# Bidirectional gated recurrence, convolution and mixture-of-experts encoder layer

A Trainium2 kernel in Tile, and a series of changes to it. Each change is traced through the code, then its result is given.

The input is transposed into the pair `xh`, `xl`, and each weight block of the projections and branches is split the same way so that `mm3` forms each product from three matmuls. Work is a list of steps: `run` splits the weights for step `n + 2`, issues the deferred closures in `later`, issues or holds the matmuls of step `n`, and resumes the generators in `tasks` from fixed step numbers on. The generators `factors` and `head` compute the recurrence from the `hgrn` pool, which `hg_ctx.close()` frees before `routing` and `chunks_b` take the space. The branches, the output projection, the router and the experts follow. Inside the `manual_schedule` blocks the named engines keep the order of the code, while the framework adds the waits between engines and for slots.

## The inputs

The reference program's inputs, by name, type and shape:

~~~text
x: float32 [1, 256, 1024]
w_in: float32 [1, 1024, 6144]
conv_w: float32 [1, 3, 512]
p_a: float32 [1, 512, 1024]
hgrn_lb_logits: float32 [2, 2, 512]
hgrn_norm_w: float32 [1, 512]
p_b: float32 [1, 512, 1024]
w_o: float32 [1, 1024, 1024]
ln1_g: float32 [1, 1024]
ln1_b: float32 [1, 1024]
w_router: float32 [1, 1024, 32]
b_router: float32 [1, 32]
w1: float32 [1, 32, 1024, 2048]
b1: float32 [1, 32, 2048]
w2: float32 [1, 32, 1024, 1024]
b2: float32 [1, 32, 1024]
ln2_g: float32 [1, 1024]
ln2_b: float32 [1, 1024]
~~~

## The kernel

This version passes the check below. Parts that the changes do not touch are left out, as marked.

~~~python
from contextlib import ExitStack
import concourse.bass as bass
import concourse.tile as tile
from concourse import mybir
from concourse._compat import with_exitstack
from concourse.bass import ds
from concourse.masks import make_identity
F32 = mybir.dt.float32
BF16 = mybir.dt.bfloat16
I32 = mybir.dt.int32
U32 = mybir.dt.uint32
F32R = mybir.dt.float32r
AF = mybir.ActivationFunctionType
OP = mybir.AluOpType
AX = mybir.AxisListType
P = 128
T = 256
NT = T // P
DM = 1024
NK = DM // P
CONV = 512
NH = 4
CH = 32
NCH = T // CH
NE = 32
TOPK = 4
DFF = 1024
CAP = 64
OFF = 1024.0
AHEAD = 400
NA, NB, NC_, ND = 4, 8, 4, 3
DN_ALPHA = 2.0 ** 0.25
LIMIT = 7.0
SW_ALPHA = 1.702
LN_EPS = 1e-5
RMS_EPS = 1e-6
@with_exitstack
def encoder(ctx: ExitStack, tc: tile.TileContext, x, w_in, conv_w, p_a, lbl, norm_w, p_b, w_o, ln1_g, ln1_b,
# ... lines 39 to 44 left out
    mm = nc.tensor.matmul
    H2 = 2 * P
    const = ctx.enter_context(tc.tile_pool(name="const", bufs=1))
    psum = ctx.enter_context(tc.tile_pool(name="psum", bufs=4, space=bass.MemoryType.PSUM))
    chunks_a = ctx.enter_context(tc.tile_pool(name="chunks_a", bufs=NA, side="right"))
    mix_ctx = ExitStack()
    m1 = mix_ctx.enter_context(tc.tile_pool(name="operands", bufs=1))
    sp = mix_ctx.enter_context(tc.tile_pool(name="split", bufs=3))
    m2_ctx = ExitStack()
    mp = m2_ctx.enter_context(tc.tile_pool(name="mixer", bufs=1))
    hg_ctx = ExitStack()
    hp = hg_ctx.enter_context(tc.tile_pool(name="hgrn", bufs=1, side="right"))
    def bank(tag, name):
        return psum.tile([P, 512], F32, name=name, tag=tag)
    def rows_chunk(src, k, pool=chunks_a, cuts=1):
        ck = pool.tile([P, 2048], F32, name="ck")
        if k == 1:
            nc.sync.dma_start(ck, src)
            return ck
        v, src = ck.rearrange("p (k f) -> p k f", k=k), src.rearrange("(k p) f -> p k f", p=P)
        for i in range(cuts):
            ks = slice(i * k // cuts, (i + 1) * k // cuts)
            nc.sync.dma_start(v[:, ks], src[:, ks])
        return v
    xs = const.tile([P, NT, DM], F32, name="xs")
    nc.sync.dma_start(xs[:, 0, :], x[0:P, :])
    nc.sync.dma_start(xs[:, 1, :], x[P:T, :])
    xh = m1.tile([P, NK, T], F32R, name="xh", tag="xh")
    xl = m1.tile([P, NK, T], F32R, name="xl", tag="xl")
    yah = m1.tile([P, 4, T], F32R, name="yah", tag="yah")
    yal = m1.tile([P, 4, T], F32R, name="yal", tag="yal")
    ybh = m1.tile([P, 4, T], F32R, name="ybh", tag="ybh")
    ybl = m1.tile([P, 4, T], F32R, name="ybl", tag="ybl")
    NR = 64
    rows = mp.tile([NR, P], F32, name="rows")
# ... lines 80 to 86 left out
    ident = const.tile([P, P], F32, name="ident")
    make_identity(nc, ident)
    mhalf = const.tile([P, 2], F32, name="mhalf")
    nc.vector.memset(mhalf, -0.5)
    for kk in range(NK // 2):
        tp = bank("b" if kk % 2 else "a", "tp")
        tv = tp.rearrange("p (k t) -> p k t", k=2)
        for k2 in range(2):
            for tt in range(NT):
                k = 2 * kk + k2
                nc.tensor.transpose(tv[:, k2, tt * P:(tt + 1) * P], xs[:, tt, k * P:(k + 1) * P], ident)
        ks = slice(2 * kk, 2 * kk + 2)
        nc.scalar.copy(xh[:, ks, :], tv)
        nc.vector.tensor_tensor(xl[:, ks, :], tv, xh[:, ks, :], op=OP.subtract)
    seg = mp.tile([P, 2 * T], F32, name="seg")
    nc.vector.memset(seg, 1.0)
    nc.vector.memset(seg.rearrange("p (c t) -> p c t", t=CH)[:, :, 0:1], 0.0)
    smask_f = mp.tile([P, 2, NT, CH], F32, name="smask_f")
# ... lines 105 to 111 left out
    smask = mp.tile([P, 2, NT, CH], U32, name="smask")
    nc.vector.tensor_copy(smask, smask_f)
    tri = const.tile([P, P], BF16, name="tri")
# ... lines 115 to 119 left out
    ones_sq = const.tile([P, P], BF16, name="ones_sq")
    nc.vector.memset(ones_sq, 1.0)
    iota_e = const.tile([P, NE], F32, name="iota_e")
    nc.gpsimd.iota(iota_e, pattern=[[1, NE]], base=0, channel_multiplier=0, allow_small_or_imprecise_dtypes=True)
    iota_s = const.tile([P, CAP], F32, name="iota_s")
    nc.gpsimd.iota(iota_s, pattern=[[1, CAP]], base=-int(OFF), channel_multiplier=0,
                   allow_small_or_imprecise_dtypes=True)
    ones_row = const.tile([1, P], F32, name="ones_row")
    nc.vector.memset(ones_row, 1.0)
    stack = const.tile([P, NE], F32, name="stack")
# ... lines 130 to 132 left out
    sel = const.tile([96, NE], BF16, name="sel")
# ... lines 134 to 136 left out
    cols = const.tile([P, NR], F32, name="cols")
# ... lines 138 to 142 left out
    lmax = mp.tile([P, 2, NH], F32, name="lmax")
    nc.vector.tensor_max(lmax, lg4[:, :, 0], lg4[:, :, 1])
    lex = mp.tile([P, 2, 2, NH], F32, name="lex")
# ... lines 146 to 148 left out
    lsum = mp.tile([P, 2, NH], F32, name="lsum")
    nc.vector.tensor_add(lsum, lex[:, :, 0], lex[:, :, 1])
    nc.vector.reciprocal(lsum, lsum)
    lb = mp.tile([P, 2, NH], F32, name="lb")
    nc.vector.tensor_mul(lb, lex[:, :, 0], lsum)
    oml = mp.tile([P, 2, NH], F32, name="oml")
    nc.vector.tensor_scalar(oml, lb, -1.0, 1.0, op0=OP.mult, op1=OP.add)
    def mm3(dst, st, mv, start, stop):
        for i, (a, b) in enumerate(((0, 0), (0, 1), (1, 0))):
            mm(dst, st[a], mv[b], start=start and i == 0, stop=stop and i == 2, skip_group_check=True)
    def two_parts(hi, lo, src, eng):
        nc.scalar.copy(hi, src)
        eng.tensor_tensor(lo, src, hi, op=OP.subtract)
    qT = mp.tile([P, NH, T], F32, name="qT", tag="qT")
    gwT = mp.tile([P, NH, T], F32, name="gwT")
    sg = mp.tile([P, 4, 2, 2, T], F32, name="sg")
    vm = hp.tile([P, NT, 2, 4, P], F32, name="vm")
    nc.gpsimd.memset(vm, 0.0)
    dgs = []
    for i in range(2):
        dg = hp.tile([P, NT, P], F32, name=f"dg{i}")
        nc.gpsimd.memset(dg, 0.0)
        dgs.append(dg)
    mxh = mxl = None
    op_, held = [], []
    steps = []
    later = []
    def add_step(src, shape, products, after=None, tiles=None):
        steps.append((src, shape, products, after, tiles))
    parts = {}
    def split(n):
        src, shape, _, _, tiles = steps[n]
        src = src()
        if tiles:
            hi, lo = tiles()
        else:
            hi = sp.tile([P] + shape, F32R, name="hi")
            lo = sp.tile([P] + shape, F32R, name="lo")
        nc.scalar.copy(hi, src)
        (nc.gpsimd if n % 4 == 3 else nc.vector).tensor_tensor(lo, src, hi, op=OP.subtract)
        parts[n] = (hi, lo)
    tasks = []
    def run(first, last):
        for n in range(first, last):
            if n + 2 < len(steps):
                split(n + 2)
            todo, later[:] = later[:], []
            for f in todo:
                f()
            _, _, products, after, _ = steps[n]
            w = parts.pop(n)
            for i in range(2):
                products(w, i)
                if i and after:
                    later.append(after)
                for t in list(tasks):
                    if n + i / 2 >= t[0] and next(t[1], "end") == "end":
                        tasks.remove(t)
    def project(c0, after, natural=False):
        state = {}
        def half(h):
            def src():
                if h == 0:
                    state["ck"] = rows_chunk(w_in[:, c0:c0 + H2], NK, cuts=2 if c0 == 1536 else 1)
                return state["ck"][:, h * 4:h * 4 + 4, :]
            def products(w, i):
                if h == 0 and i == 0:
                    state["ps"] = bank("a", "pj").rearrange("p (i f) -> p i f", i=2)
                pv = state["ps"]
                s = slice(i * P, (i + 1) * P)
                for k4 in range(4):
                    k = h * 4 + k4
                    st, sp_ = h == 0 and i == 0 and k4 == 0, k == NK - 1
                    if natural:
                        mm3(pv[:, i, :], (xh[:, k, s], xl[:, k, s]), (w[0][:, k4, :], w[1][:, k4, :]), st, sp_)
                    else:
                        mm3(pv[:, i, :], (w[0][:, k4, s], w[1][:, k4, s]), (xh[:, k, :], xl[:, k, :]), st, sp_)
            return src, products
        for h in range(2):
            src, products = half(h)
            add_step(src, [4, H2], products, (lambda: after(state["ps"])) if h else None)
    sig, vs, fac = {}, {}, {}
    def got_q(p):
        def f(ps):
            hs = slice(2 * p, 2 * p + 2)
            nc.scalar.activation(qT[:, hs, :], ps, AF.Sigmoid)
            later.append(lambda: nc.vector.tensor_mul(qT[:, hs, :], qT[:, hs, :], ps))
        return f
    def got_f(p, d):
        def f(ps):
            if d == 0:
                sig[p] = hp.tile([P, 2, 2, T], F32, name="s", tag="s", bufs=3)
            nc.scalar.activation(sig[p][:, d], ps, AF.Sigmoid)
        return f
    def got_i(p):
        def f(ps):
            vs[p] = hp.tile([P, NT, 2, P], F32, name="v", bufs=2)
            nc.vector.tensor_copy(vs[p], ps.rearrange("p n (h e) -> p n h e", h=2))
        return f
    def factors(p):
        s = sig[p]
        for d in range(2):
            for h2 in range(2):
                h = 2 * p + h2
                nc.vector.tensor_scalar(s[:, d, h2], s[:, d, h2], oml[:, d, h:h + 1], lb[:, d, h:h + 1], op0=OP.mult,
                                        op1=OP.add)
        yield
        lf = hp.tile([P, 2, 2, T], F32, name="lf")
        nc.scalar.activation(lf, s, AF.Ln)
        kk = hp.tile([P, 2, 2, T], F32, name="kk")
        nc.gpsimd.tensor_scalar(kk, s, -1.0, 1.0, op0=OP.mult, op1=OP.add)
        yield
        b = hp.tile([P, 2, 2 * T], F32, name="b")
        lff = lf.rearrange("p d h t -> p d (h t)")
        nc.vector.tensor_tensor_scan(b[:, 0, :], seg, lff[:, 0, :], 0.0, op0=OP.mult, op1=OP.add)
        nc.vector.tensor_tensor_scan(b[:, 1, ::-1], seg, lff[:, 1, ::-1], 0.0, op0=OP.mult, op1=OP.add)
        yield
        p0, nchk = b.ap[0], 2 * NCH
        b4 = b.rearrange("p d (c t) -> p d c t", t=CH)
        bref = bass.AP(tensor=b.tensor, offset=b.offset + CH // 2 - 1, ap=[p0, [2 * T + 1, 2], [CH, nchk], [0, CH]])
        blast = bass.AP(tensor=b.tensor, offset=b.offset + CH - 1, ap=[p0, [2 * T - CH + 1, 2], [CH, nchk], [0, CH]])
        qt = hp.tile([P, 2, 2, T], F32, name="qt")
        kt = hp.tile([P, 2, 2, T], F32, name="kt")
        kd = hp.tile([P, 2, 2, T], F32, name="kd")
        flat = lambda z: z.rearrange("p d h t -> p (d h t)")
        four = lambda z: z.rearrange("p d h (c t) -> p d (h c) t", t=CH)
        xx = hp.tile([P, 2, 2, T], F32, name="xx", tag="s", bufs=3)
        nc.vector.tensor_tensor(four(xx), b4, bref, op=OP.subtract)
        nc.gpsimd.tensor_tensor(four(kd), blast, b4, op=OP.subtract)
        yield
        qb = qT[:, None, 2 * p:2 * p + 2, :].to_broadcast([P, 2, 2, T])
        nc.scalar.activation(flat(qt), flat(xx), AF.Exp)
        yield
        nc.scalar.activation(flat(kt), flat(xx), AF.Exp, scale=-1.0)
        nc.vector.tensor_mul(qt, qt, qb)
        yield
        nc.scalar.activation(flat(kd), flat(kd), AF.Exp)
        nc.vector.tensor_mul(kt, kt, kk)
        yield
        eb, qp = lf, xx
        nc.scalar.activation(flat(eb), b.rearrange("p d t -> p (d t)"), AF.Exp)
        nc.gpsimd.tensor_tensor(kd, kd, kk, op=OP.mult)
        yield
        nc.gpsimd.tensor_tensor(qp, eb, qb, op=OP.mult)
        for c4 in range(4):
            r = slice(c4 * CH, (c4 + 1) * CH)
            nc.vector.tensor_copy(vm[r, :, :, c4, :], vs[p][r])
        fac[p] = (qt, kt, kd, qp, eb)
        yield
    def head(h):
# ... lines 299 to 302 left out
        for d in range(2):
            for tt in range(NT):
                for c4 in range(4):
                    sl = slice(tt * P + c4 * CH, tt * P + (c4 + 1) * CH)
                    mm(sc[c4 * CH:(c4 + 1) * CH, d, tt, :], kt[:, d, h2, sl], qt[:, d, h2, sl], start=True, stop=True)
        ktp = bank("b", "ktp")
# ... lines 309 to 312 left out
        cf = hp.tile([P, 2, NT, CH], F32, name="cf", bufs=2)
        nc.gpsimd.memset(cf, 0.0)
        yield
        kn = hp.tile([P, 2, NT, P], F32, name="kn", bufs=2)
        nc.scalar.copy(kn, kv4)
        nc.vector.copy_predicated(cf, smask, sc)
        for c4 in range(4):
            r = slice(c4 * CH, (c4 + 1) * CH)
            nc.vector.tensor_add(dg[r, :, r], cf[r, 0], cf[r, 1])
        yield
        S = hp.tile([P, 2, NCH, P], F32, name="S")
        for i in range(2):
            kvp = []
            for d in range(2):
                tt = i if d == 0 else 1 - i
                kvp.append(bank("b", "kvp").rearrange("p (c e) -> p c e", c=4))
                mm(kvp[d], kn[:, d, tt, :], vm[:, tt, h2, :, :], start=True, stop=True)
            yield
            for n in range(4 * i, min(4 * i + 4, NCH - 1)):
                for d in range(2):
                    step = 1 if d == 0 else -1
                    c = (0 if d == 0 else NCH - 1) + step * n
                    if n == 0:
                        nc.vector.tensor_copy(S[:, d, c + step, :], kvp[d][:, c % 4, :])
                    else:
                        last = c * CH + (CH - 1 if d == 0 else 0)
                        nc.vector.scalar_tensor_tensor(S[:, d, c + step, :], S[:, d, c, :],
                                                       eb[:, d, h2, last:last + 1], kvp[d][:, c % 4, :], op0=OP.mult,
# ... lines 341 to 343 left out
        for tt in range(NT):
            mm(o[:, tt, :], dg[:, tt, :], v[:, tt, h2, :], start=True, stop=False, skip_group_check=True)
            todo = [(d, tt * 4 + c4) for d in range(2) for c4 in range(4)
                    if (d, tt * 4 + c4) not in ((0, 0), (1, NCH - 1))]
            for d, c in todo:
                c4 = c % 4
                mm(o[c4 * CH:(c4 + 1) * CH, tt, :], qp[:, d, h2, c * CH:(c + 1) * CH], S[:, d, c, :], start=False,
                   stop=True, skip_group_check=True)
        yield
        yb = hp.tile([P, NT, P], F32, name="yb", bufs=2)
        ss = hp.tile([P, NT], F32, name="ss", bufs=2)
# ... lines 355 to 358 left out
        rs = hp.tile([P, NT], F32, name="rs", bufs=2)
# ... lines 360 to 373 left out
    def got_c(p):
        def f(ps):
            cz[p] = (mp.tile([P, 2, T], F32, name="cc"), mp.tile([P, 2, T + 2], F32, name="z"))
            nc.scalar.copy(cz[p][0], ps)
            nc.gpsimd.memset(cz[p][1][:, :, 0:1], 0.0)
            nc.gpsimd.memset(cz[p][1][:, :, T + 1:T + 2], 0.0)
        return f
    def got_h(p):
        def f(ps):
            cc, z = cz[p]
            nc.vector.tensor_mul(z[:, :, 1:T + 1], cc, ps)
            def conv():
                for i in range(2):
                    j = 2 * p + i
                    nc.vector.tensor_scalar(cc[:, i], z[:, i, 0:T], taps[:, 0, j:j + 1], None, op0=OP.mult)
                    for n in (1, 2):
                        nc.vector.scalar_tensor_tensor(cc[:, i], z[:, i, n:n + T], taps[:, n, j:j + 1], cc[:, i],
                                                       op0=OP.mult, op1=OP.add)
            later.append(conv)
        return f
    def got_b(p):
        def f(ps):
            cc, z = cz[p]
            nc.vector.tensor_mul(cc, cc, ps)
            later.append(lambda: two_parts(yah[:, 2 * p:2 * p + 2, :], yal[:, 2 * p:2 * p + 2, :], cc, nc.gpsimd))
        return f
    def got_g(p):
        def f(ps):
            hs = slice(2 * p, 2 * p + 2)
            nc.scalar.activation(gwT[:, hs, :], ps, AF.Sigmoid)
            def silu():
                for i in range(2):
                    h = 2 * p + i
                    nc.vector.scalar_tensor_tensor(gwT[:, h, :], gwT[:, h, :], nw[:, h:h + 1], ps[:, i, :],
                                                   op0=OP.mult, op1=OP.mult)
            later.append(silu)
        return f
    def got_gate(q, i):
        return lambda ps: nc.scalar.activation(sg[:, q, i], ps, AF.Sigmoid)
    wr = const.tile([P, NK, NE], F32, name="wr")
    br_col = mp.tile([NE, 1], F32, name="br_col")
    bsp = const.tile([96, 3 * DM], BF16, name="bsp")
    rrow = const.tile([P, 2, NE], F32, name="rrow")
    def load_small():
        nc.sync.dma_start(wr, w_r.rearrange("(k p) e -> p k e", p=P))
        nc.sync.dma_start(br_col, b_r.rearrange("a e -> e a"))
        yield
    def biases():
        for i, src in enumerate((b1[:, 0:DM], b1[:, DM:2 * DM], b2)):
            bf = mp.tile([96, DM], F32, name="bf", tag="qT")
            dst = bsp[:, i * DM:(i + 1) * DM]
            for r in range(3):
                nc.sync.dma_start(bf[r * NE:(r + 1) * NE, :], src)
            yield
            yield
            nc.scalar.copy(dst, bf)
            yield
            for r in range(1, 3):
                for q in range(r, 3):
                    s = slice(q * NE, (q + 1) * NE)
                    nc.gpsimd.tensor_tensor(bf[s], bf[s], dst[s], op=OP.subtract)
                    yield
                    nc.scalar.copy(dst[s], bf[s])
            yield
    def router_constants():
        gb = cols[:, 32:48].rearrange("p (i k) -> p k i", i=2)
        pe_ = bank("b", "pe_")
        for k in range(NK):
            g = slice(k % 4 * NE, (k % 4 + 1) * NE)
            mm(pe_[g, 0:2], wr[:, k, :], gb[:, k, :], start=k < 4, stop=k >= 4)
        yield
        nc.vector.tensor_tensor(wr, wr, g1c[:, :, None].to_broadcast([P, NK, NE]), op=OP.mult)
        rcol = mp.tile([P, 2], F32, name="rcol")
        nc.vector.tensor_copy(rcol, pe_[:, 0:2])
        nc.vector.tensor_add(rcol[0:NE, 1:2], rcol[0:NE, 1:2], br_col)
        yield
        pr_ = bank("b", "pr_")
        for i in range(2):
            mm(pr_[:, i * NE:(i + 1) * NE], rcol[:, 1 - i:2 - i].to_broadcast([P, P]), stack, start=True, stop=True)
        yield
        nc.vector.tensor_copy(rrow, pr_[:, 0:2 * NE].rearrange("p (i e) -> p i e", i=2))
        yield
    def branch(q, i):
        w, yh, yl = ((p_a, yah, yal), (p_b, ybh, ybl))[i]
        state = {}
        def src():
            if q % 2 == 0:
                branch_ck[i] = rows_chunk(w[:, q // 2 * 512:(q // 2 + 1) * 512], 4)
            return branch_ck[i][:, :, (q % 2) * H2:(q % 2 + 1) * H2]
        def products(wp, jj):
            if jj == 0:
                state["ps"] = bank("a", "ab").rearrange("p (i t) -> p i t", i=2)
            s = slice(jj * P, (jj + 1) * P)
            for k in range(4):
                mm3(state["ps"][:, jj, :], (wp[0][:, k, s], wp[1][:, k, s]), (yh[:, k, :], yl[:, k, :]),
                    jj == 0 and k == 0, k == 3)
        def after():
            nc.vector.tensor_mul(sg[:, q, i], sg[:, q, i], state["ps"])
            if i:
                def mix():
                    nc.vector.tensor_tensor(sg[:, q, 0], sg[:, q, 0], sg[:, q, 1], op=OP.add)
                    two_parts(mxh[:, 2 * q:2 * q + 2, :], mxl[:, 2 * q:2 * q + 2, :], sg[:, q, 0], nc.vector)
                mix()
        add_step(src, [4, H2], products, after)
    branch_ck = {}
    def out_step(k):
        def src():
            if k % 2 == 0:
                branch_ck["o"] = rows_chunk(w_o[k * P:(k + 2) * P, :], 2)
            return branch_ck["o"][:, k % 2, :]
        def products(w, tt):
            if k >= 4:
                if tt:
                    held.append((k, w))
                return
            if k == 0 and tt == 0:
                op_.extend([bank("b", f"op{n}{i}") for i in range(2)] for n in range(NT))
            for i in range(2):
                c, s = slice(i * 512, (i + 1) * 512), slice(tt * P, (tt + 1) * P)
                mm3(op_[tt][i], (mxh[:, k, s], mxl[:, k, s]), (w[0][:, c], w[1][:, c]), k == 0, False)
        tiles = None
        if k >= 6:
            tags = ("yah", "yal") if k == 6 else ("ybh", "ybl")
            tiles = lambda: [m1.tile([P, 1024], F32R, name=f"wo{k}{i}", tag=t) for i, t in enumerate(tags)]
        add_step(src, [1024], products, None, tiles)
    for p in range(2):
        project(1536 + p * H2, got_q(p))
        for d in range(2):
            project(2048 + d * 512 + p * H2, got_f(p, d))
        project(3072 + p * H2, got_i(p), natural=True)
        project(512 + p * H2, got_c(p))
        project(1024 + p * H2, got_h(p))
        project(p * H2, got_b(p))
        project(3584 + p * H2, got_g(p))
    for q in range(4):
        for i in range(2):
            project(4096 + i * DM + q * H2, got_gate(q, i))
    n_in = len(steps)
    for q in range(4):
        for i in range(2):
            branch(q, i)
    n_br = len(steps)
    for k in range(NK):
        out_step(k)
    tasks += [[3, load_small()], [7, factors(0)], [12, head(0)], [13, head(1)], [23, factors(1)], [28, head(2)],
              [29, head(3)], [34, biases()], [44, router_constants()]]
    ENG = {mybir.EngineType.PE, mybir.EngineType.Activation, mybir.EngineType.DVE, mybir.EngineType.Pool}
    with tc.manual_schedule(engines=ENG):
        split(0)
        split(1)
        run(0, 36)
    hg_ctx.close()
    rt = ctx.enter_context(tc.tile_pool(name="routing", bufs=1, side="right", reuse_waits="tile"))
    chunks_b = ctx.enter_context(tc.tile_pool(name="chunks_b", bufs=NB, side="right", reuse_waits="tile"))
    with tc.manual_schedule(engines=ENG):
        run(36, n_in)
        mxh = m1.tile([P, NK, T], F32R, name="mxh", tag="xh")
        mxl = m1.tile([P, NK, T], F32R, name="mxl", tag="xl")
        run(n_in, n_br + 4)
        assert not tasks
    m2_ctx.close()
    chunks_c = ctx.enter_context(tc.tile_pool(name="chunks_c", bufs=NC_, side="right", reuse_waits="tile"))
    run(n_br + 4, n_br + NK)
    def wo_part(tt, i, part):
        c, s = slice(i * 512, (i + 1) * 512), slice(tt * P, (tt + 1) * P)
        for k, w in part:
            mm3(op_[tt][i], (mxh[:, k, s], mxl[:, k, s]), (w[0][:, c], w[1][:, c]), False, k == NK - 1)
    def moe_tile(n):
        shape, dt, bufs = {"g": ([P, 512], F32, 1), "s": ([P, 512], F32, 2), "a": ([P, 512], F32, 1),
                           "aT": ([P, 4, P], F32, 2), "ys": ([P, 2, 512], F32, 1), "gT": ([P, 2, NT, P], F32, 2),
                           "br": ([1, 512], F32, 1), "gated": ([P, NT, 3, CAP], F32, 1), "xg": ([P, NK, 2 * CAP], F32, 2),
                           "oneh": ([P, NT, 2, CAP], F32, 2)}[n]
        return (rt if n in ("xg", "oneh") else ep).tile(shape, dt, name=n, tag=n, bufs=bufs)
    def norm_factors(stats, tag):
        mv = rt.tile([P, 2], F32, name=f"mv{tag}")
        nc.vector.bn_aggr(mv, stats)
        ve = rt.tile([P, 1], F32, name=f"ve{tag}")
        nc.vector.tensor_scalar(ve, mv[:, 1:2], LN_EPS, None, op0=OP.add)
        rs = rt.tile([P, 1], F32, name=f"rs{tag}")
        nc.gpsimd.tensor_tensor(rs, ve, mhalf[:, 0:1], op=OP.pow)
        return mv[:, 0:1], rs
    zn = xs
    msk = rt.tile([P, NT, NE], BF16, name="msk")
    mx = rt.tile([P, NT, 8], F32, name="mx")
    oh = rt.tile([P, NT * TOPK, NE], F32, name="oh")
    pos = const.tile([P, NT, NE], F32, name="pos")
    oneh0 = moe_tile("oneh")
    g0 = [None, None]
    def gather0(tt, ks=range(NK)):
        for k in ks:
            if tt == 0 and k % 4 == 0:
                g0[k // 4] = bank("b", f"g0{k}")
            mm(g0[k // 4][:, k % 4 * P:(k % 4 + 1) * P], zn[:, tt, k * P:(k + 1) * P],
               oneh0[:, tt].rearrange("p e s -> p (e s)"), start=tt == 0 and k % 4 == 0, stop=tt == 1,
               skip_group_check=True)
    def route(tt):
        hT = rt.tile([P, NK, P], F32, name="hT", tag="xg", bufs=2)
        st = rt.tile([P, 2, 6], F32, name=f"st1{tt}")
        for i in range(2):
            s = slice(i * 512, (i + 1) * 512)
            nc.vector.scalar_tensor_tensor(zn[:, tt, s], xs[:, tt, s], DN_ALPHA, op_[tt][i], op0=OP.mult, op1=OP.add)
            if i == 0:
                yield
            tp = bank("a", "htp")
            for k4 in range(4):
                k = i * 4 + k4
                nc.tensor.transpose(tp[:, k4 * P:(k4 + 1) * P], zn[:, tt, k * P:(k + 1) * P], ident)
            nc.scalar.copy(hT[:, i * 4:i * 4 + 4, :], tp.rearrange("p (k t) -> p k t", k=4))
            if i == 0:
                yield
        for i in range(2):
            nc.vector.bn_stats(st[:, i, :], zn[:, tt, i * 512:(i + 1) * 512])
        mu, rs = norm_factors(st, f"1{tt}")
        nm = rt.tile([P, 2], F32, name=f"nm{tt}")
        nc.vector.tensor_scalar(nm[:, 0:1], mu, -1.0, None, op0=OP.mult)
# ... lines 589 to 593 left out
        r4 = rt.tile([P, P], F32, name="r4")
# ... lines 595 to 599 left out
        lg = rt.tile([P, NE], F32, name="lg")
        nc.vector.scalar_tensor_tensor(lg, rrow[:, 1, :], nm[:, 0:1], lp, op0=OP.mult, op1=OP.add)
        nc.vector.scalar_tensor_tensor(lg, lg, rs, rrow[:, 0, :], op0=OP.mult, op1=OP.add)
        for i in range(2):
            s = slice(i * 512, (i + 1) * 512)
            nc.scalar.activation(zn[:, tt, s], zn[:, tt, s], AF.Identity, bias=nm[:, 1:2], scale=rs)
        ix = rt.tile([P, 8], U32, name="ix")
        nc.vector.max(mx[:, tt, :], lg)
        nc.vector.max_index(ix, mx[:, tt, :], lg)
        ixf = rt.tile([P, TOPK], F32, name="ixf")
        nc.vector.tensor_copy(ixf, ix[:, 0:TOPK])
        oht = oh[:, tt * TOPK:(tt + 1) * TOPK, :]
        nc.vector.tensor_tensor(oht, iota_e[:, None, :].to_broadcast([P, TOPK, NE]),
                                ixf[:, :, None].to_broadcast([P, TOPK, NE]), op=OP.is_equal)
        with nc.allow_low_precision("zeros and ones"):
            nc.vector.tensor_reduce(msk[:, tt, :], oht.rearrange("p k e -> p e k"), axis=AX.X, op=OP.add)
        yield
        pp = bank("a", "pp")[:, 0:NE]
        if tt:
            mm(pp, ones_sq, msk[:, 0, :], start=True, stop=False)
        mm(pp, tri, msk[:, tt, :], start=tt == 0, stop=True)
        nc.vector.tensor_copy(pos[:, tt, :], pp)
# ... lines 622 to 624 left out
    with tc.manual_schedule(engines={mybir.EngineType.PE, mybir.EngineType.DVE}):
        r0, r1 = route(0), route(1)
        wo_part(0, 0, held)
        wo_part(0, 1, held[:2])
        next(r0)
        next(r0)
        wo_part(0, 1, held[2:])
        wo_part(1, 0, held[:2])
        next(r0)
        wo_part(1, 0, held[2:3])
        next(r0)
        wo_part(1, 0, held[3:])
        next(r0)
        wo_part(1, 1, held[:3])
        next(r1)
        next(r0)
        wo_part(1, 1, held[3:])
        next(r1)
        gather0(0, range(4))
        next(r1)
        gather0(0, range(4, NK))
        for _ in range(3):
            next(r1)
        gather0(1)
    def gathered(gp, xg, kk):
        for k4 in range(4):
            k = 4 * kk + k4
            src = gp[:, k4 * P:(k4 + 1) * P]
            if kk:
                nc.scalar.activation(xg[:, k, :], src, AF.Identity, bias=b1c[:, k:k + 1], scale=g1c[:, k:k + 1])
            else:
                nc.vector.tensor_scalar(xg[:, k, :], src, g1c[:, k:k + 1], b1c[:, k:k + 1], op0=OP.mult, op1=OP.add)
    mix_ctx.close()
    ep = ctx.enter_context(tc.tile_pool(name="experts", bufs=1, reuse_waits="tile"))
    chunks_d = ctx.enter_context(tc.tile_pool(name="chunks_d", bufs=ND, side="right", reuse_waits="tile"))
    acc = ep.tile([P, NT, DM], F32, name="acc")
# ... lines 661 to 664 left out
    e4 = rt.tile([P, NT, TOPK], F32, name="e4")
    nc.vector.tensor_tensor(e4, mx[:, :, 0:TOPK], mx[:, :, 0:1].to_broadcast([P, NT, TOPK]), op=OP.subtract)
    nc.scalar.activation(e4, e4, AF.Exp)
    s4 = rt.tile([P, NT], F32, name="s4")
# ... lines 669 to 673 left out
    gt = const.tile([P, NT, NE], F32, name="gt")
    nc.vector.tensor_reduce(gt, oh.rearrange("p (n k) e -> p n e k", n=NT), axis=AX.X, op=OP.add)
    gov = const.tile([P, NT, NE], F32, name="gov")
# ... lines 677 to 680 left out
    over = rt.tile([1, 2], F32, name="over")
    nc.vector.tensor_reduce(over[:, 0:1], cnt[0:1, 0:NE], axis=AX.X, op=OP.max)
    nc.vector.tensor_scalar(over[:, 1:2], over[:, 0:1], float(CAP), None, op0=OP.is_gt)
    over_i = const.tile([1, 1], I32, name="over_i")
# ... lines 685 to 687 left out
    def slot():
        turn[0] += 1
        return ring[(turn[0] - 1) % len(ring)]
    def load_w1(e, pools=None):
        return [rows_chunk(w1[e, k * P:(k + 1) * P, :], 1, pools.pop(0) if pools else slot()) for k in range(NK)]
    def load_w2(e):
        return [rows_chunk(w2[e, 2 * q * P:(2 * q + 2) * P, :], 2, slot()) for q in range(4)]
    def row_b(cols_, half):
        ps = bank("b", "row_b")
        for k4 in range(4):
            k = half * 4 + k4
            mm(ps[:, k4 * P:(k4 + 1) * P], cols_[:, k:k + 1].to_broadcast([P, P]), ident, start=True, stop=True)
        return ps
    def gather(g):
        es = slice(2 * g, 2 * g + 2)
        oneh = moe_tile("oneh")
        nc.vector.tensor_tensor(oneh, iota_s[:, None, None, :].to_broadcast([P, NT, 2, CAP]),
                                pos[:, :, es, None].to_broadcast([P, NT, 2, CAP]), op=OP.is_equal)
        xg = moe_tile("xg")
        for kk in range(2):
            gp = bank("b", "gthp")
            for k4 in range(4):
                k = 4 * kk + k4
                for tt in range(NT):
                    mm(gp[:, k4 * P:(k4 + 1) * P], zn[:, tt, k * P:(k + 1) * P],
                       oneh[:, tt].rearrange("p e s -> p (e s)"), start=tt == 0, stop=tt == NT - 1)
            gathered(gp, xg, kk)
        return oneh, xg
    def scatter_weights(g, oneh):
        es = slice(2 * g, 2 * g + 2)
        gated = moe_tile("gated")
        nc.vector.tensor_tensor(gated[:, :, 0:2], oneh, gt[:, :, es, None].to_broadcast([P, NT, 2, CAP]), op=OP.mult)
        nc.vector.tensor_copy(gated[:, :, 2], gated[:, :, 0])
        tp = bank("b", "gtp").rearrange("p (o n t) -> p o n t", o=2, n=NT)
        for tt in range(NT):
            for o in range(2):
                nc.tensor.transpose(tp[:, o, tt, :], gated[:, tt, o:o + 2].rearrange("p e s -> p (e s)"), ident)
        gT = moe_tile("gT")
        nc.scalar.copy(gT, tp)
        return gT
    def swiglu(gl, ln):
        g, s, a = moe_tile("g"), moe_tile("s"), moe_tile("a")
        nc.vector.tensor_scalar(g, gl, LIMIT, None, op0=OP.min)
        nc.scalar.activation(s, g, AF.Sigmoid, scale=SW_ALPHA)
        nc.vector.tensor_scalar(a, ln, LIMIT, -LIMIT, op0=OP.min, op1=OP.max)
        nc.gpsimd.tensor_tensor(g, g, s, op=OP.mult)
        nc.vector.scalar_tensor_tensor(a, a, 1.0, g, op0=OP.add, op1=OP.mult)
        return a
    def bias_mm(dst, e, lo, n=512):
        mm(dst, sel[:, e:e + 1].to_broadcast([96, CAP]), bsp[:, lo:lo + n], start=True, stop=False)
    def first_layer(e, xg, c1):
        e2 = e % 2
# ... lines 740 to 743 left out
        for k in range(NK):
            for i in range(2):
                for ct in range(2):
                    lo = i * DFF + ct * 512
                    mm(hb[i][ct * 64:(ct + 1) * 64, :], xg[:, k, e2 * CAP:(e2 + 1) * CAP], c1[k][:, lo:lo + 512],
                       start=False, stop=k == NK - 1)
        a = swiglu(hb[0], hb[1])
        tp = bank("a", "atp")
# ... lines 752 to 756 left out
    def second_bias(e, y):
        for half in range(2):
            ct = half ^ (e % 2)
            bias_mm(y[half][ct * 64:(ct + 1) * 64, :], e, 2 * DFF + half * 512)
    def second_layer(e, y, aT, c2):
        second_bias(e, y)
        for kt in range(NK):
            hh, j = kt // 4, kt % 4
            for half in range(2):
                ct = half ^ (e % 2)
                mm(y[half][ct * 64:(ct + 1) * 64, :], aT[:, j, hh * 64:(hh + 1) * 64],
                   c2[kt // 2][:, kt % 2, half * 512:(half + 1) * 512], start=False, stop=kt == NK - 1)
    def combine(g, y, gT):
        ys = moe_tile("ys")
        for half in range(2):
            nc.scalar.copy(ys[:, half, :], y[half])
        for tt in range(NT):
            for half in range(2):
                cb = bank("b", "cb")
                mm(cb, gT[:, half, tt, :], ys[:, half, :], start=True, stop=True)
                s = slice(half * 512, (half + 1) * 512)
                if g == 0:
                    nc.vector.tensor_copy(acc[:, tt, s], cb)
                else:
                    nc.vector.tensor_add(acc[:, tt, s], acc[:, tt, s], cb)
    LAST = NE // 2 - 1
    for g in range(LAST):
# ... lines 784 to 793 left out
        if g == 4:
            for i in range(2):
                s = slice(i * 512, (i + 1) * 512)
                g_b, b_b = row_b(g1c, i), row_b(b1c, i)
                for tt in range(NT):
# ... lines 799 to 805 left out
    n_early = min(len(early), NK)
    c1b = [rows_chunk(w1[eb_, k * P:(k + 1) * P, :], 1, early.pop(0)) for k in range(n_early)]
    more = nc.values_load(over_i[0:1, 0:1], min_val=0, max_val=1)
    with tc.If(more > 0):
        with tc.For_i(0, NE, 1) as e:
            gcol = ep.tile([P, NT, 1], F32, name="gcol")
            nc.vector.tensor_copy(gcol, gov[:, :, ds(e, 1)])
            def bias(src, lo, dst):
                r = moe_tile("br")
                nc.sync.dma_start(r, src[ds(e, 1), lo:lo + 512])
                mm(dst, ones_row, r, start=True, stop=False)
            for tt in range(NT):
                hT2 = rt.tile([P, NK, P], F32, name="hT2", tag="xg", bufs=2)
                for kk in range(2):
                    tp = bank("b", "rhtp")
                    for k4 in range(4):
                        k = kk * 4 + k4
                        nc.tensor.transpose(tp[:, k4 * P:(k4 + 1) * P], zn[:, tt, k * P:(k + 1) * P], ident)
# ... lines 824 to 831 left out
                aT2 = ep.tile([P, NK, P], F32, name="aT2", tag="ys")
# ... lines 833 to 857 left out
    CW = 256
    c2b = []
    src = w2[eb_].rearrange("(k p) (h f) -> p k h f", p=P, h=2)
    for c in range(2):
        for kh in range(2):
            ck = slot().tile([P, 2048], F32, name="ck").rearrange("p (k h f) -> p k h f", k=4, h=2)
# ... lines 864 to 871 left out
    g2_b, b2_b = (slot().tile([P, 2048], F32, name="ck")[:, 0:DM] for _ in range(2))
# ... lines 873 to 876 left out
    st2 = [ep.tile([P, 4, 6], F32, name=f"st2{tt}") for tt in range(NT)]
    def last_layer(c):
# ... lines 879 to 887 left out
        ys = ep.tile([P, 2, CW], F32, name="ysc", tag="s", bufs=2)
# ... lines 889 to 891 left out
    def last_combine(c, ys):
        cs = slice(c * CW, (c + 1) * CW)
        for tt in range(NT):
            cb = bank("b", "cbc").rearrange("p (h f) -> p h f", h=2)
            for half in range(2):
                mm(cb[:, half, :], gT[:, half, tt, :], ys[:, half, :], start=True, stop=True)
            av = acc[:, tt, :].rearrange("p (h f) -> p h f", h=2)[:, :, cs]
            nc.vector.tensor_add(av, av, cb)
            for half in range(2):
                nc.vector.bn_stats(st2[tt][:, 2 * c + half, :], av[:, half, :])
# ... lines 902 to 906 left out
    for tt, i in ((0, 0), (1, 1), (0, 1), (1, 0)):
# ... lines 908 to 910 left out
        if (tt, i) == (1, 1):
            nm2 = ep.tile([P, 1], F32, name="nm2")
# ... lines 913 to 920 left out
_INS = ["x", "w_in", "conv_w", "p_a", "hgrn_lb_logits", "hgrn_norm_w", "p_b", "w_o", "ln1_g", "ln1_b",
        "w_router", "b_router", "w1", "b1", "w2", "b2", "ln2_g", "ln2_b"]
_OUTS = [((1, 256, 1024), "float32")]
def kernel(**inputs):
# ... lines 925 to 931 left out
    for name in _INS:
        a = _np.ascontiguousarray(inputs[name])
        arrays[f"in_{name}_dram"] = a
        args.append(nc.dram_tensor(f"in_{name}_dram", a.shape, _mybir.dt.from_np(a.dtype), kind="ExternalInput").ap())
    for i, (shape, dtype) in enumerate(_OUTS):
        dt = _mybir.dt.from_np(_np.dtype(dtype))
        args.append(nc.dram_tensor(f"out_{i}_dram", shape, dt, kind="ExternalOutput").ap())
# ... lines 939 to 944 left out
~~~

## The check

Each version is built for the chip and then run in the instruction-level simulator with its race detector on. The run must end, and the outputs must be finite and agree with the reference within bounds. A version can fail by a data race (a PSUM bank conflict among them), a semaphore race, a deadlock, NaN or inf, wrong values, a read of memory that it has not written, or a refusal by the build. The simulator fills memory that was never written with NaN and refuses most reads of bytes that still belong to an earlier tile. Tile gives a tile its slot at its first write; tiles of one tag take their slots in the order in which the code first writes them, while other ready work may be reordered; a deadlock over slots is found when the kernel is built.

## Change 1, to the kernel above

~~~diff
--- before.py
+++ after.py
@@ -504,6 +504,7 @@
         project(512 + p * H2, got_c(p))
         project(1024 + p * H2, got_h(p))
         project(p * H2, got_b(p))
+    for p in range(2):
         project(3584 + p * H2, got_g(p))
     for q in range(4):
         for i in range(2):
~~~

The change takes the two `got_g` projections out of the loop that issues the other projections and issues both after that loop, just before the gate projections. Two things are to be checked: whether `gwT` holds its finished values for each head before `head` reads them, and whether `factors(1)` and the earlier `sig[1]` and `vs[1]` tiles still find their inputs and slots in order.

A projection takes two steps, and its `after` is issued at the head of the step that follows. Without `got_g`, each pass of the loop takes fourteen steps, 0 to 13 and 14 to 27; `got_g(0)` takes 28 and 29, and `got_g(1)` takes 30 and 31. The sigmoid therefore first writes `gwT[:, 0:2, :]` in step 30, and `silu` follows in step 31.

`[12, head(0)]` still starts that head at 12.0 and can resume it every half step after, at thirty-six points before step 30. `head(3)`, resumed from 29.0, draws `yb`, `ss` and `rs` from `hp` before the close that follows step 35, so fourteen resumptions carry a head through those lines. `head(0)` is through them by 18.5. Its read of `gwT` is issued with no write in front of it, so it has no producer to wait for and takes bytes never written.

The other place holds. `sig[1]` is written in steps 18 and 20 and `vs[1]` in 22, ahead of `factors(1)` at 23.0, within three `s` slots and two `v` slots.

Verdict: it reads memory that it has not written, or goes out of bounds.

Result: the version read memory that it had not written, or went out of bounds.

~~~text
RuntimeError: Attempt to read data for sbuf tensor gwT_182 (id: 33) accessed memory that's uninitialized
~~~

## Change 2, to the kernel above

This one passes the check and is taken as given; a later change starts from it.

~~~diff
--- before.py
+++ after.py
@@ -196,14 +196,12 @@
             for f in todo:
                 f()
             _, _, products, after, _ = steps[n]
-            w = parts.pop(n)
-            for i in range(2):
-                products(w, i)
-                if i and after:
-                    later.append(after)
-                for t in list(tasks):
-                    if n + i / 2 >= t[0] and next(t[1], "end") == "end":
-                        tasks.remove(t)
+            products(parts.pop(n))
+            if after:
+                later.append(after)
+            for t in list(tasks):
+                if n >= t[0] and next(t[1], "end") == "end":
+                    tasks.remove(t)
     def project(c0, after, natural=False):
         state = {}
         def half(h):
@@ -211,18 +209,19 @@
                 if h == 0:
                     state["ck"] = rows_chunk(w_in[:, c0:c0 + H2], NK, cuts=2 if c0 == 1536 else 1)
                 return state["ck"][:, h * 4:h * 4 + 4, :]
-            def products(w, i):
-                if h == 0 and i == 0:
+            def products(w):
+                if h == 0:
                     state["ps"] = bank("a", "pj").rearrange("p (i f) -> p i f", i=2)
                 pv = state["ps"]
-                s = slice(i * P, (i + 1) * P)
-                for k4 in range(4):
-                    k = h * 4 + k4
-                    st, sp_ = h == 0 and i == 0 and k4 == 0, k == NK - 1
-                    if natural:
-                        mm3(pv[:, i, :], (xh[:, k, s], xl[:, k, s]), (w[0][:, k4, :], w[1][:, k4, :]), st, sp_)
-                    else:
-                        mm3(pv[:, i, :], (w[0][:, k4, s], w[1][:, k4, s]), (xh[:, k, :], xl[:, k, :]), st, sp_)
+                for i in range(2):
+                    s = slice(i * P, (i + 1) * P)
+                    for k4 in range(4):
+                        k = h * 4 + k4
+                        st, sp_ = h == 0 and i == 0 and k4 == 0, k == NK - 1
+                        if natural:
+                            mm3(pv[:, i, :], (xh[:, k, s], xl[:, k, s]), (w[0][:, k4, :], w[1][:, k4, :]), st, sp_)
+                        else:
+                            mm3(pv[:, i, :], (w[0][:, k4, s], w[1][:, k4, s]), (xh[:, k, :], xl[:, k, :]), st, sp_)
             return src, products
         for h in range(2):
             src, products = half(h)
@@ -460,13 +459,13 @@
             if q % 2 == 0:
                 branch_ck[i] = rows_chunk(w[:, q // 2 * 512:(q // 2 + 1) * 512], 4)
             return branch_ck[i][:, :, (q % 2) * H2:(q % 2 + 1) * H2]
-        def products(wp, jj):
-            if jj == 0:
-                state["ps"] = bank("a", "ab").rearrange("p (i t) -> p i t", i=2)
-            s = slice(jj * P, (jj + 1) * P)
-            for k in range(4):
-                mm3(state["ps"][:, jj, :], (wp[0][:, k, s], wp[1][:, k, s]), (yh[:, k, :], yl[:, k, :]),
-                    jj == 0 and k == 0, k == 3)
+        def products(wp):
+            ps = state["ps"] = bank("a", "ab").rearrange("p (i t) -> p i t", i=2)
+            for jj in range(2):
+                s = slice(jj * P, (jj + 1) * P)
+                for k in range(4):
+                    mm3(ps[:, jj, :], (wp[0][:, k, s], wp[1][:, k, s]), (yh[:, k, :], yl[:, k, :]),
+                        jj == 0 and k == 0, k == 3)
         def after():
             nc.vector.tensor_mul(sg[:, q, i], sg[:, q, i], state["ps"])
             if i:
@@ -481,16 +480,16 @@
             if k % 2 == 0:
                 branch_ck["o"] = rows_chunk(w_o[k * P:(k + 2) * P, :], 2)
             return branch_ck["o"][:, k % 2, :]
-        def products(w, tt):
+        def products(w):
             if k >= 4:
-                if tt:
-                    held.append((k, w))
+                held.append((k, w))
                 return
-            if k == 0 and tt == 0:
-                op_.extend([bank("b", f"op{n}{i}") for i in range(2)] for n in range(NT))
-            for i in range(2):
-                c, s = slice(i * 512, (i + 1) * 512), slice(tt * P, (tt + 1) * P)
-                mm3(op_[tt][i], (mxh[:, k, s], mxl[:, k, s]), (w[0][:, c], w[1][:, c]), k == 0, False)
+            if k == 0:
+                op_.extend([bank("b", f"op{tt}{i}") for i in range(2)] for tt in range(NT))
+            for tt in range(NT):
+                for i in range(2):
+                    c, s = slice(i * 512, (i + 1) * 512), slice(tt * P, (tt + 1) * P)
+                    mm3(op_[tt][i], (mxh[:, k, s], mxl[:, k, s]), (w[0][:, c], w[1][:, c]), k == 0, False)
         tiles = None
         if k >= 6:
             tags = ("yah", "yal") if k == 6 else ("ybh", "ybl")
@@ -501,6 +500,9 @@
         for d in range(2):
             project(2048 + d * 512 + p * H2, got_f(p, d))
         project(3072 + p * H2, got_i(p), natural=True)
+    for p in range(2):
+        project(3584 + p * H2, got_g(p))
+    for p in range(2):
         project(512 + p * H2, got_c(p))
         project(1024 + p * H2, got_h(p))
         project(p * H2, got_b(p))
@@ -515,18 +517,17 @@
     n_br = len(steps)
     for k in range(NK):
         out_step(k)
-    tasks += [[3, load_small()], [7, factors(0)], [12, head(0)], [13, head(1)], [23, factors(1)], [28, head(2)],
-              [29, head(3)], [34, biases()], [44, router_constants()]]
+    tasks += [[3, load_small()], [7, factors(0)], [16, head(0)], [18, head(1)], [23, factors(1)], [32, head(2)],
+              [34, head(3)], [34, biases()], [44, router_constants()]]
     ENG = {mybir.EngineType.PE, mybir.EngineType.Activation, mybir.EngineType.DVE, mybir.EngineType.Pool}
     with tc.manual_schedule(engines=ENG):
         split(0)
         split(1)
-        run(0, 36)
+        run(0, n_in)
     hg_ctx.close()
     rt = ctx.enter_context(tc.tile_pool(name="routing", bufs=1, side="right", reuse_waits="tile"))
     chunks_b = ctx.enter_context(tc.tile_pool(name="chunks_b", bufs=NB, side="right", reuse_waits="tile"))
     with tc.manual_schedule(engines=ENG):
-        run(36, n_in)
         mxh = m1.tile([P, NK, T], F32R, name="mxh", tag="xh")
         mxl = m1.tile([P, NK, T], F32R, name="mxl", tag="xl")
         run(n_in, n_br + 4)
~~~

## Change 3, on top of change 2

~~~diff
--- before.py
+++ after.py
@@ -506,7 +506,6 @@
         project(512 + p * H2, got_c(p))
         project(1024 + p * H2, got_h(p))
         project(p * H2, got_b(p))
-        project(3584 + p * H2, got_g(p))
     for q in range(4):
         for i in range(2):
             project(4096 + i * DM + q * H2, got_gate(q, i))
~~~

The change removes the `got_g` projection that follows `got_b`, leaving the earlier pair as the only ones and lowering `n_in` by four steps. Two things are to be checked: whether the remaining `got_g` steps complete `gwT` before each `head` reads it, and whether `head(3)` issues its last access to a `hgrn` tile before `hg_ctx.close()` at the lower `n_in`.

The remaining `got_g(0)` takes steps 16 and 17, and `got_g(1)` takes 18 and 19. The sigmoid is issued at the head of the next step and `silu` one step later, so `gwT[:, 0:2, :]` is finished in step 19 and `gwT[:, 2:4, :]` in step 21. `silu` folds the norm weight `nw` into `gwT`, the factor for the normalised `yb`, and `yb` is drawn after five passes of the printed `yield` lines of `head`, the one in the loop over `i` counting twice. Heads start in steps 16, 18, 32 and 34 and are resumed once per step, so these reads come no earlier than steps 21, 23, 37 and 39. Each product is issued in front of them.

Twenty-four projections now give `n_in` the value 48. `head(3)` can be resumed in steps 34 to 47, fourteen times, before the close. The kernel above can resume the same generator from 29.0 through 35.5, also fourteen times, before its own close, so the last `hgrn` access stays in front. `got_c(1)` moves up to steps 26 and 27; its copy opens the next `cc` in step 28, after `two_parts` reads the old one in 27.

Verdict: it passes the check.

Result: the version passed the check.

## Change 4, to the kernel above

~~~diff
--- before.py
+++ after.py
@@ -521,12 +521,12 @@
     with tc.manual_schedule(engines=ENG):
         split(0)
         split(1)
-        run(0, 36)
+        run(0, 39)
     hg_ctx.close()
     rt = ctx.enter_context(tc.tile_pool(name="routing", bufs=1, side="right", reuse_waits="tile"))
     chunks_b = ctx.enter_context(tc.tile_pool(name="chunks_b", bufs=NB, side="right", reuse_waits="tile"))
     with tc.manual_schedule(engines=ENG):
-        run(36, n_in)
+        run(39, n_in)
         mxh = m1.tile([P, NK, T], F32R, name="mxh", tag="xh")
         mxl = m1.tile([P, NK, T], F32R, name="mxl", tag="xl")
         run(n_in, n_br + 4)
~~~

The change moves the boundary between the two scheduled blocks, with `hg_ctx.close()` and the opening of `routing` and `chunks_b`, from step 36 to step 39. Two things are to be checked: whether the `pj` bank begun in step 38 accumulates correctly when step 39 falls in the next block, and whether tiles of `routing` and `chunks_b` wait for the last accesses to the `hgrn` space.

The gate projections begin at step 32, so `got_gate(1, 1)` holds steps 38 and 39. Step 38 takes the bank and issues 24 matmuls, of which only the first carries `start`. Step 39 takes the same view from `state["ps"]` and issues 24 more with `start` false, using `parts[39]` made in step 37. The PSUM page of the Trainium skill states that such a matmul adds where the written bit is set and overwrites where it is clear. The bank's reader, the sigmoid, is issued in step 40, so the slot stays held across the boundary and the sum continues in it.

`factors(1)` fills `fac[1]` at 27.0, and `head(3)` starts at 29.0. It can be resumed twenty times through 38.5 before `hg_ctx.close()`; the kernel above closes after fourteen, so every `hgrn` access is issued in front. `routing` and `chunks_b` then take that space with `reuse_waits="tile"`. The release of a tile depends on all its accessors, so a first write into the reused bytes waits for them.

Verdict: it passes the check.

Result: the version passed the check.
